# A change to a kernel

A Trainium2 kernel in Tile. Each change is traced through the code before it is run; then its result is given, and at the end why.

## The inputs

From the reference program:

~~~python
D_MODEL = 1024
BATCH = 1
SEQ = 1024
DEPTH = 1
CTX_LEN = 256
GRID_W = 64
N_HEADS = 16
N_KV_HEADS = 4
GROUP = N_HEADS // N_KV_HEADS
HEAD_DIM = D_MODEL // N_HEADS
ATTN_WIDTH = N_HEADS * HEAD_DIM
KV_WIDTH = N_KV_HEADS * HEAD_DIM
WINDOW = 128
Q_BLOCK = 128
ROPE_BASE = 10000.0
CONV_WIDTH = D_MODEL
CONV_SIZE = 3
N_EXPERTS = 16
EXPERT_FF = D_MODEL
CAPACITY_FACTOR = 2
N_MOD = 6
IN_WIDTH = ATTN_WIDTH + 2 * KV_WIDTH + 3 * CONV_WIDTH + 2 * D_MODEL
EPS = 1e-6
NEG_INF = -1e30
kernel_name = "hybrid_gated_swa_shortconv_ecmoe_dit"
_drawn_inputs = setup_inputs
def setup_inputs(seed: int = 0) -> dict:
    key = jax.random.key(seed)
    ks = jax.random.split(key, 20)
    f32 = jnp.float32
    def nrm(k, shape, scale):
        return jax.random.normal(k, shape, f32) * scale
    return {
        'x': nrm(ks[0], (BATCH, SEQ, D_MODEL), 1.0),
        'c': nrm(ks[1], (BATCH, D_MODEL), 1.0),
        'ctx': nrm(ks[2], (BATCH, CTX_LEN, D_MODEL), 1.0),
        'c_ctx': nrm(ks[3], (D_MODEL,), 1.0),
        'w_mod': nrm(ks[4], (DEPTH, D_MODEL, N_MOD * D_MODEL), 0.5 * D_MODEL ** -0.5),
        'b_mod': nrm(ks[5], (DEPTH, N_MOD * D_MODEL), 0.02),
        'norm1_g': 1.0 + nrm(ks[6], (DEPTH, D_MODEL), 0.02),
        'w_in': nrm(ks[7], (DEPTH, D_MODEL, IN_WIDTH), D_MODEL ** -0.5),
        'attn_sink': nrm(ks[8], (DEPTH, N_KV_HEADS, GROUP), 0.5),
        'conv_w': nrm(ks[9], (DEPTH, CONV_SIZE, CONV_WIDTH), CONV_SIZE ** -0.5),
        'w_proj_attn': nrm(ks[10], (DEPTH, ATTN_WIDTH, D_MODEL), ATTN_WIDTH ** -0.5),
        'w_proj_conv': nrm(ks[11], (DEPTH, CONV_WIDTH, D_MODEL), CONV_WIDTH ** -0.5),
        'w_out': nrm(ks[12], (DEPTH, D_MODEL, D_MODEL), D_MODEL ** -0.5),
        'norm2_g': 1.0 + nrm(ks[13], (DEPTH, D_MODEL), 0.02),
        'w_router': nrm(ks[14], (DEPTH, D_MODEL, N_EXPERTS), D_MODEL ** -0.5),
        'w_exp_gate': nrm(ks[15], (DEPTH, N_EXPERTS, D_MODEL, EXPERT_FF), D_MODEL ** -0.5),
        'w_exp_up': nrm(ks[16], (DEPTH, N_EXPERTS, D_MODEL, EXPERT_FF), D_MODEL ** -0.5),
        'w_exp_down': nrm(ks[17], (DEPTH, N_EXPERTS, EXPERT_FF, D_MODEL), EXPERT_FF ** -0.5),
        'final_norm_g': 1.0 + nrm(ks[18], (D_MODEL,), 0.02),
    }
def setup_inputs(seed=0):
    import zlib
    import numpy as np
    out = dict(_drawn_inputs(seed))
    spreads = {}
    factors = {'ctx': 15.206,
     'b_mod': 2.909,
     'norm1_g': 6.835,
     'attn_sink': 8.0,
     'norm2_g': 43.393,
     'final_norm_g': 8.52,
     'c_ctx': 4.507}
    for name, (base, spread) in spreads.items():
        noise = np.random.default_rng([zlib.crc32(name.encode()), seed]).standard_normal(out[name].shape)
        drawn = base * np.exp(spread * noise) if base else spread * noise
        out[name] = jnp.asarray(drawn.astype(out[name].dtype))
    for name, factor in factors.items():
        out[name] = (out[name] * factor).astype(out[name].dtype)
    return out
~~~

## The kernel

This version passes the check below. Parts that the changes do not touch are left out, as marked.

~~~python
from contextlib import ExitStack, nullcontext
import concourse.bass as bass
import concourse.tile as tile
from concourse import mybir
from concourse._compat import with_exitstack
from concourse.masks import make_identity
F32 = mybir.dt.float32
FR = mybir.dt.float32r
BF = mybir.dt.bfloat16
I32 = mybir.dt.int32
AF = mybir.ActivationFunctionType
OP = mybir.AluOpType
PSUM = bass.MemoryType.PSUM
# ... lines 14 to 22 left out
def hybrid_layer(ctx, tc, x, c, cx, c_ctx, w_mod, b_mod, norm1_g, w_in, attn_sink, conv_w,
# ... lines 24 to 30 left out
    def mm3(wh, wl, xs, first=True, last=True):
# ... lines 32 to 47 left out
    def psT():
        return ps.tile([128, 512], F32, name="psT", bufs=2)
# ... lines 50 to 132 left out
    prow = psT()
# ... lines 134 to 149 left out
    jsh = mc.tile([128, 10], I32, name="jsh")
    ksh = mc.tile([128, 8], F32, name="ksh")
    def small_tables():
# ... lines 153 to 155 left out
        nc.sync.dma_start(out=ksh, in_=rconst[:, 408:416])
        prow = psT()
# ... lines 158 to 161 left out
    def first_cols():
        prow = psT()
# ... lines 164 to 232 left out
    def turn_cols(ts, k):
        pt = psT()
        for j, t in enumerate(ts):
            nc.tensor.transpose(pt[:, j * 128:(j + 1) * 128], xts[t][:, k * 128:(k + 1) * 128], ident)
        return pt[:, 0:len(ts) * 128]
    def modulate(pt, k, dh, dl, s):
        mt = qk.tile([128, 512], F32, name="ks", bufs=2)[:, 0:pt.shape[-1]]
        A, S = mA[:, k, s:s + 1], mS[:, k, s:s + 1]
        nc.scalar.activation(out=dh, in_=pt, func=AF.Identity, scale=A, bias=S)
        if k % 2:
            nc.scalar.activation(out=mt, in_=pt, func=AF.Identity, scale=A, bias=S)
        else:
            nc.vector.tensor_scalar(mt, pt, A, S, op0=OP.mult, op1=OP.add)
        nc.vector.tensor_tensor(out=dl, in0=mt, in1=dh.bitcast(F32), op=OP.subtract)
    def modulate_part(pt, k, hf):
# ... lines 248 to 250 left out
        modulate(pt, k, X[0, k // 4, hf][:, k % 4], X[1, k // 4, hf][:, k % 4], 0)
# ... lines 252 to 331 left out
    def kv_post(pa, ci, t0):
# ... lines 333 to 352 left out
        for t in range(2):
            for hl, kx in ((0, kh), (1, kl)):
                pt = psT().bitcast(FR)
                for g in range(G):
                    nc.tensor.transpose(pt[:, g * 128:(g + 1) * 128], kx[:, t, g].rearrange("p a d -> p (a d)"), identr)
                ks = qk.tile([128, G, 128], FR, name="ks", bufs=2)
                eng = nc.vector.tensor_copy if hl else nc.scalar.copy
                eng(out=ks, in_=pt.bitcast(F32).rearrange("p (g b) -> p g b", g=G))
                nc.scalar.dma_start(out=kd[:, :, hl, (kc + t) * 128:(kc + t + 1) * 128].rearrange("g p f -> p g f"),
                                    in_=ks.bitcast(F32))
    def q_post(pa, qg, t0):
# ... lines 364 to 367 left out
        for t in range(2):
            for gg in range(2):
                pt = psT().bitcast(FR)
                for h in range(4):
                    nc.tensor.transpose(pt[:, h * 128:(h + 1) * 128],
                                        q2[:, t, gg * 4 + h].rearrange("p a d -> p (a d)"), identr)
                qs = qk.tile([128, 512], FR, name="ks",bufs=2) if gg else qk.tile([128, 512], FR, name="qs", bufs=2)
                eng = nc.vector.tensor_copy if gg else nc.scalar.copy
                eng(out=qs, in_=pt.bitcast(F32))
# ... lines 377 to 383 left out
    with tc.manual_schedule(engines={mybir.EngineType.PE, mybir.EngineType.DVE, mybir.EngineType.Activation}):
# ... lines 385 to 398 left out
        for jb in range(4):
            k = 2 * jb
            nxt = [(k + 2, 0), (k + 2, 1), (k + 3, 0), (k + 3, 1)] if jb < 3 else []
            if jb:
                mr = mod_take(jb)
                if nxt:
                    mod_split(*nxt[0])
# ... lines 406 to 417 left out
            if jb == 0:
                mod_split(*nxt[0])
            if jb:
                step(k - 1, (1,))
            for nh in nxt[1:]:
                mod_split(*nh)
            if nxt:
                wg += wgroup_split(jb + 1, wraw[jb + 1])
                if jb:
                    mod_mult(*nxt[0])
                step(k, (0, 1))
                for nh in nxt[1 if jb else 0:]:
# ... lines 430 to 486 left out
    class Unit:
# ... lines 488 to 535 left out
        def turn(self, ci):
            pt = psT()
            for h in range(4):
                nc.tensor.transpose(pt[:, h * 128:(h + 1) * 128], self.pr[h][:, ci * 128:(ci + 1) * 128], ident)
            th = at.tile([128, 512], FR, name="th", bufs=3)
            tl = at.tile([128, 512], FR, name="tl", bufs=3)
            nc.scalar.copy(out=th, in_=pt)
            nc.vector.tensor_tensor(out=tl, in0=pt, in1=th.bitcast(F32), op=OP.subtract)
# ... lines 544 to 562 left out
        add, sub = ((lambda o, a, b, op=op: nc.gpsimd.tensor_tensor(out=o, in0=a, in1=b, op=op)) for op in (OP.add, OP.subtract))
# ... lines 564 to 596 left out
    for n in range(len(order)):
        cur = units.pop(0)
        nxt = Unit(*order[n + 2]) if n + 2 < len(order) else None
        units.append(nxt)
# ... lines 601 to 603 left out
        for s in range(nch + 1):
            if s < nch:
                cur.turn(s)
            if nxt and s < 4:
                nxt.scores(s)
                if s == 3:
                    nxt.normalise()
# ... lines 611 to 660 left out
    def spread_row(dst, src):
        nc.sync.dma_start(out=dst[0:1], in_=src)
        for hf in range(2):
            hs = slice(hf * 512, hf * 512 + 512)
            pt = psT()
            nc.tensor.matmul(pt, lhsT=ones[0:1].to_broadcast([1, 128]), rhs=dst[0:1, hs], start=True, stop=True)
            nc.scalar.copy(out=dst[:, hs], in_=pt)
# ... lines 668 to 692 left out
    class Pair:
# ... lines 694 to 716 left out
        def banks(self):
            self.b = [psT(), psT(), psB(), psF()] if self.n % 2 else [psa.tile([128, 512], F32, name=f"w{c}") for c in range(4)]
# ... lines 719 to 799 left out
    takes = (("t1", (tx, "t1")), ("t3", (tx, "t3")), ("b11", (0, 0)), ("b22", (1, 1)), ("t4", (tx, "t4")), ("t2", (tx, "t2")), ("b21", (1, 0)))
# ... lines 801 to 818 left out
    def op_split(which, j):
# ... lines 820 to 823 left out
        for eng, ks in parts:
            nc.scalar.copy(out=hi[:, ks], in_=lo[:, ks].bitcast(F32))
            eng.tensor_tensor(out=lo[:, ks], in0=lo[:, ks].bitcast(F32), in1=hi[:, ks].bitcast(F32), op=OP.subtract)
# ... lines 827 to 889 left out
    for n in range(NP):
        cur.banks()
        nxt = None
# ... lines 893 to 895 left out
        for slot in range(7):
            if n in (2, 5, 8, 12) and slot == 6:
                st["row"].total([psT(), psT()] if n % 2 == 0 else [psa.tile([128, 512], F32, name=f"w{c}") for c in range(2)])
            cur.product(slot)
            if slot == 0:
# ... lines 901 to 906 left out
                if not last:
                    nxt = Pair(n + 1)
# ... lines 909 to 922 left out
            elif slot == 2:
# ... lines 924 to 932 left out
                if nxt:
                    nxt.sums13()
# ... lines 935 to 938 left out
            elif slot == 4:
# ... lines 940 to 942 left out
                if nxt:
                    nxt.split22()
# ... lines 945 to 955 left out
            elif slot == 6:
                if nxt:
                    nxt.sums24()
            for f in turn.pop(n * 7 + slot, ()):
                f()
        prev, cur = cur, nxt
# ... lines 962 to 1028 left out
    ro_cm = tc.tile_pool(name="ro", bufs=1, side="right", reuse_waits="tile")
    ro = ro_cm.__enter__()
    aff = ro.tile([128, NT, E], F32, name="aff")
    blkb = ro.tile([128, 128], BF, name="blkb")
    tri = ro.tile([128, 128], BF, name="tri")
    onesb = ro.tile([128, 128], BF, name="onesb")
    cnt8 = ro.tile([128, NT], F32, name="cnt8")
    tru = ro.tile([128, T], BF, name="tru")
    rsc = ro.tile([128, T], BF, name="rsc")
# ... lines 1038 to 1065 left out
    def turn_x1(x1t, k0, kn):
        pt = psT()[:, 0:kn * 128]
        for j in range(kn):
            nc.tensor.transpose(pt[:, j * 128:(j + 1) * 128], x1t[:, (k0 + j) * 128:(k0 + j + 1) * 128], ident)
        eng = nc.scalar.copy if k0 % 8 == 0 else nc.vector.tensor_copy
        xT = stage.tile([128, 4, 128], F32, name="gs", bufs=2)
        eng(out=xT[:, 0:kn], in_=pt.rearrange("p (a b) -> p a b", a=kn))
        return [xT[:, j] for j in range(kn)]
    def turn_split(x1t):
        lo = stage.tile([128, NK, 128], FR, name="wlo", bufs=2)
        xT = []
        for kk in (slice(0, 4), slice(4, 8)):
            pt = psT()
            for j in range(4):
                k = kk.start + j
                nc.tensor.transpose(pt[:, j * 128:(j + 1) * 128], x1t[:, k * 128:(k + 1) * 128], ident)
            ptv = pt.rearrange("p (a b) -> p a b", a=4)
# ... lines 1083 to 1087 left out
    def logits(xT):
        pl = psT()[0:2 * E, 0:128]
# ... lines 1090 to 1095 left out
    def route_turned(t, lT):
        pl = psT()[:, 0:2 * E]
# ... lines 1098 to 1102 left out
    def route(t, pl):
        sm = ro.tile([128, 2], F32, name="sm", bufs=2)
        lg = ro.tile([128, E], F32, name="lg", bufs=2)
# ... lines 1106 to 1111 left out
        rep = ro.tile([128, E, 8], F32, name="rep", bufs=2)
# ... lines 1113 to 1121 left out
    def router_row():
        pl = psT()
# ... lines 1124 to 1131 left out
    def router_spread(bc):
        pl = psT()
# ... lines 1134 to 1185 left out
    ssp = ro.tile([128, 3], F32, name="ssp")
# ... lines 1187 to 1197 left out
    def residual_part(n):
        cs, pa = parts[n], pas[n]
        nc.vector.tensor_tensor(out=pa, in0=pa, in1=g1r[:, cs], op=OP.mult)
        nc.vector.tensor_tensor(out=x1t[:, cs], in0=x1t[:, cs], in1=pa, op=OP.add)
    def square_part(n):
        nc.scalar.activation(out=pas[n], in_=x1t[:, parts[n]], func=AF.Square, accum_out=ssp[:, n:n + 1])
    sst = ss2[:, t:t + 1]
    with tc.manual_schedule(engines={mybir.EngineType.PE, mybir.EngineType.DVE, mybir.EngineType.Activation}):
        part(0, range(0, 5))
        repeat(t - 2)
        xT = turn_split(xs[t - 1])
        part(0, range(5, NK))
        residual_part(0)
        part(1, range(2))
        lT = logits(xT)
        part(1, range(2, 4))
        route_turned(t - 1, lT)
        square_part(0)
        normed(t - 1, xs.pop(t - 1))
        part(1, range(4, NK))
        xT = turn_x1(x1t, 0, 4)
        residual_part(1)
        square_part(1)
        part(2, range(3))
        pl = psT()[:, 0:E]
        route_mm(xT, pl, range(4))
        repeat(t - 1)
        cnt7 = ro.tile([128, 1], F32, name="cnt7")
        nc.vector.tensor_reduce(out=cnt7, in_=cnt8[:, 0:NT - 1], axis=mybir.AxisListType.X, op=OP.add)
        part(2, range(3, 6))
        xT += turn_x1(x1t, 4, 7 - 4)
        nc.vector.tensor_tensor(out=sst, in0=ssp[:, 0:1], in1=ssp[:, 1:2], op=OP.add)
        nc.vector.tensor_scalar(sst, sst, 1.0 / D, EPS, op0=OP.mult, op1=OP.add)
        part(2, range(6, NK))
        route_mm(xT, pl, range(4, 7))
        residual_part(2)
        square_part(2)
        xT += turn_x1(x1t, 7, 8 - 7)
        nc.vector.scalar_tensor_tensor(out=sst, in0=ssp[:, 2:3], scalar=1.0 / D, in1=sst, op0=OP.mult, op1=OP.add)
        nc.gpsimd.tensor_tensor(out=r2[:, t:t + 1], in0=sst, in1=nhalf[:, 0:1], op=OP.pow)
        route_mm(xT, pl, range(7, 8))
        route(t, pl)
        repeat(t)
    keep_x1(t, x1t)
    hx2 = raw_tile()
    nc.scalar.activation(out=hx2, in_=x1t, func=AF.Copy, scale=r2[:, t:t + 1])
    nc.gpsimd.tensor_tensor(out=hx2, in0=hx2, in1=g2nr, op=OP.mult)
    nc.gpsimd.tensor_tensor(out=hx2, in0=hx2, in1=sh2r, op=OP.add)
    nc.gpsimd.dma_start(out=hd[t * 128:(t + 1) * 128], in_=hx2)
    o_cm.__exit__(None, None, None)
    stage_cm.__exit__(None, None, None)
    mo_cm = tc.tile_pool(name="mo", bufs=1, reuse_waits="tile")
    mo = mo_cm.__enter__()
    for nm, shape in (("xeh", [128, NK, 128]), ("xel", [128, NK, 128])):
        mo.tile(shape, FR, name=nm)
    for i in range(11):
        mo.tile([128, 1024], F32, name=f"er{i}")
    unit_no = [0]
    ring = [(mp, f"mp{i}") for i in range(8)] + [(mep, f"m{a}{q}{h}") for q in range(4) for a in "hl" for h in range(2)]
    ring += [(mo, f"er{i}") for i in range(11)]
    early = ring[:22] + [(mo, nm) for nm in ("hhh", "hhl")] + ring[22:]
    mats = [(w_g, 0), (w_u, 0)]
    for e in range(E - 1):
        mats += [(w_g, e + 1), (w_u, e + 1), (w_d, e)]
    mats.append((w_d, E - 1))
    loaded = []
    def load_unit(eng):
        n = unit_no[0]
        unit_no[0] += 1
        pool, nm = early[n] if n < len(early) else ring[(n - len(early)) % len(ring)]
        raw = pool.tile([128, 1024], F32, name=nm)
        (w, e), k = mats[n // NK], n % NK
        eng.dma_start(out=raw, in_=w[e][k * 128:k * 128 + 128])
        loaded.append(raw)
    split_no = [0]
    def wunit():
        if not loaded:
            load_unit(nc.sync)
        raw = loaded.pop(0)
        split_no[0] += 1
# ... lines 1278 to 1287 stand in the diff
        if rd == 0:
            nc.vector.tensor_scalar(over, cnt8[:, NT - 1:NT], cnt7, float(CAP), op0=OP.add, op1=OP.is_ge)
        else:
            cnt = ro.tile([128, 1], F32, name="cnt", bufs=2)
# ... lines 1292 to 1304 stand in the diff
                over_base = ro.tile([128, 1], F32, name="obase", bufs=2)
                nc.vector.tensor_tensor(out=over_base, in0=base, in1=ksh[:, rd + 2:rd + 3], op=OP.add)
            else:
                pre = nxt
        else:
            inc = ro.tile([128, 1], I32, name="inc", bufs=2)
            nc.vector.tensor_scalar(inc, pj, -1.0, step_, op0=OP.add, op1=OP.mult)
            if rd < 9:
                nc.vector.tensor_tensor(out=cand, in0=inc, in1=trial, op=OP.bitwise_or)
            nc.vector.tensor_tensor(out=pre, in0=pre, in1=inc, op=OP.bitwise_or)
        if 6 <= rd < 8:
            trial = ro.tile([128, 1], I32, name="trial", bufs=2)
            nc.vector.tensor_tensor(out=trial, in0=pre, in1=jsh[:, rd + 2:rd + 3], op=OP.bitwise_or)
    tb = ro.tile([128, 128], F32, name="rep", bufs=2)
    nc.vector.tensor_copy(out=tb, in_=pre.bitcast(F32).to_broadcast([128, 128]))
    pt = psT()
    nc.tensor.transpose(pt[:, 0:128], tb, ident)
    tau = ro.tile([128, E], F32, name="tau")
    nc.vector.tensor_copy(out=tau, in_=pt[:, 0:128].rearrange("p (e j) -> p e j", j=8)[:, :, 0])
    ge = ro.tile([128, 2, NT, E], BF, name="ge")
    need = ro.tile([128, E], F32, name="need")
    pos = ro.tile([128, NT, E], F32, name="pos")
    sel = ro.tile([128, NT, E], F32, name="sel")
    posm = rp.tile([128, NT, E], BF, name="posm")
    def places(es):
        n = es.stop - es.start
        taub = tau[:, None, es].to_broadcast([128, NT, n])
        nc.vector.tensor_tensor(out=ge[:, 0, :, es], in0=aff[:, :, es], in1=taub, op=OP.is_gt)
        nc.vector.tensor_tensor(out=ge[:, 1, :, es], in0=aff[:, :, es], in1=taub, op=OP.is_equal)
        ptot = psT()[:, 0:n]
        for t in range(NT):
            nc.tensor.matmul(ptot, lhsT=onesb, rhs=ge[:, 0, t, es], start=(t == 0), stop=(t == NT - 1))
        pcu = psT()
        pvg, pve = (pcu[:, a * 128:a * 128 + NT * n].rearrange("p (t e) -> p t e", t=NT) for a in range(2))
        for a, pv in enumerate((pvg, pve)):
            nc.tensor.matmul(pv, lhsT=tri, rhs=ge[:, a, :, es], start=True, stop=False)
            for s in range(1, NT):
                nc.tensor.matmul(pv[:, s:NT], lhsT=onesb, rhs=ge[:, a, 0:NT - s, es], start=False, stop=(s == NT - 1))
        nc.vector.tensor_scalar(need[:, es], ptot, -1.0, float(CAP), op0=OP.mult, op1=OP.add)
        needb = need[:, None, es].to_broadcast([128, NT, n])
        s_, p_ = sel[:, :, es], pos[:, :, es]
        nc.vector.tensor_tensor(out=p_, in0=pve, in1=needb, op=OP.min)
        nc.vector.tensor_tensor(out=s_, in0=pve, in1=needb, op=OP.is_le)
        nc.vector.tensor_tensor(out=p_, in0=pvg, in1=p_, op=OP.add)
        nc.vector.tensor_tensor(out=s_, in0=s_, in1=ge[:, 1, :, es], op=OP.mult)
        nc.vector.tensor_tensor(out=s_, in0=s_, in1=ge[:, 0, :, es], op=OP.add)
        nc.vector.tensor_tensor(out=posm[:, :, es], in0=p_, in1=s_, op=OP.mult)
    places(slice(0, 1))
    rem = ro.tile([128, NT, E], F32, name="rep", bufs=2)
    nc.vector.tensor_copy(out=aux[:, :, :, 2], in_=aff)
    nc.vector.tensor_tensor(out=rem, in0=aff, in1=aux[:, :, :, 2], op=OP.subtract)
    nc.vector.tensor_copy(out=aux[:, :, :, 3], in_=rem)
    nc.vector.tensor_tensor(out=rem, in0=rem, in1=aux[:, :, :, 3], op=OP.subtract)
    nc.vector.tensor_copy(out=aux[:, :, :, 4], in_=rem)
    idxs = rp.tile([128, E], I32, name="idxs")
    gates = rp.tile([128, E], F32, name="gates")
    def one_hot(e):
        oneh = ro.tile([128, NT, 128], BF, name="rsc") if e == 0 else (m2 if e < 4 else mo).tile([128, NT, 128], BF, name="ye" if e < 4 else "part", bufs=1 if e < 4 else 8)
        nc.vector.tensor_tensor(out=oneh, in0=slot[:, None, :].to_broadcast([128, NT, 128]),
                                in1=posm[:, :, e:e + 1].to_broadcast([128, NT, 128]), op=OP.is_equal)
        return oneh
    def pick(es):
        pi = psT()
        for n, e in enumerate(es):
            oneh = one_hot(e)
            for t in range(NT):
                alone = es == [0]
                nc.tensor.matmul(pi[:, n * 5:n * 5 + 5], lhsT=oneh[:, t], rhs=aux[:, t, e],
                                 start=(t == 0), stop=(t == NT - 1 and not alone))
                if alone:
                    nc.tensor.matmul(pi[:, 0:1], lhsT=oneh[:, t], rhs=t128[:, t:t + 1], start=False, stop=(t == NT - 1))
        n = len(es)
        sb = mo.tile([128, 8, 5], F32, name="picked", bufs=1)[:, 0:n]
        e0 = es[0]
        piv = pi[:, 0:n * 5].rearrange("p (n a) -> p n a", a=5)
        if e0 == 0:
            nc.vector.tensor_copy(out=idxs[:, e0:e0 + 1], in_=piv[:, :, 0])
        nc.vector.tensor_copy(out=sb, in_=piv)
        if e0:
            nc.vector.scalar_tensor_tensor(out=idxs[:, e0:e0 + n], in0=sb[:, :, 1], scalar=128.0, in1=sb[:, :, 0],
                                           op0=OP.mult, op1=OP.add)
        nc.vector.tensor_tensor(out=sb[:, :, 3], in0=sb[:, :, 3], in1=sb[:, :, 4], op=OP.add)
        nc.vector.tensor_tensor(out=gates[:, e0:e0 + n], in0=sb[:, :, 2], in1=sb[:, :, 3], op=OP.add)
    def transpose_split(src, n):
        h_ = mo.tile([128, NK, 128], FR, name=n + "h", bufs=1)
        l_ = mo.tile([128, NK, 128], FR, name=n + "l", bufs=1)
        for kk in range(2):
            pt = psT()
            for j in range(4):
                k = kk * 4 + j
                nc.tensor.transpose(pt[:, j * 128:(j + 1) * 128], src[:, k * 128:(k + 1) * 128], ident)
            ks = slice(kk * 4, kk * 4 + 4)
            ptv = pt.rearrange("p (a b) -> p a b", a=4)
# ... lines 1398 to 1400 left out
    def mm_nat(outs, ah, al):
        for k in range(NK):
            hi, lo = ahead.pop(0) if ahead else wunit()
# ... lines 1404 to 1442 left out
    first = tc.manual_schedule(engines={mybir.EngineType.Pool})
# ... lines 1444 to 1461 left out
    for e in range(E):
# ... lines 1463 to 1476 left out
        if e == E - 2:
# ... lines 1478 to 1480 left out
            po = psT().bitcast(BF)
# ... lines 1482 to 1581 left out
~~~

## The check

Each version is built for the chip and then run in the instruction-level simulator with its race detector on. The run must end, and the outputs must be finite and agree with the reference within bounds. A version can fail by a data race, a semaphore race, a deadlock, NaN or inf, wrong values, a read of memory that it has not written, or a refusal by the build. The simulator fills memory that was never written with NaN and refuses most reads of bytes that still belong to an earlier tile. Tile gives a tile its slot at its first write; tiles of one tag take their slots in the order in which the code first writes them, while other ready work may be reordered; a deadlock over slots is found when the kernel is built.

## Change 1, to the kernel above

~~~diff
--- before.py
+++ after.py
@@ -1278,10 +1278,10 @@
         hi = mo.tile([128, 1024], FR, name="part", bufs=8)
         lo = mo.tile([128, 1024], FR, name="part", bufs=8)
         nc.scalar.copy(out=hi, in_=raw)
-        eng = nc.gpsimd if split_no[0] <= 4 else nc.vector
+        eng = nc.gpsimd if split_no[0] <= 3 else nc.vector
         eng.tensor_tensor(out=lo, in0=raw, in1=hi.bitcast(F32), op=OP.subtract)
         return hi, lo
-    ahead = [wunit() for k in range(4)]
+    ahead = [wunit() for k in range(3)]
     base, over_base = ksh[:, 0:1], ksh[:, 1:2]
     for rd in range(10):
         over = ro.tile([128, 1], BF, name="over", bufs=2)
@@ -1292,13 +1292,14 @@
             nc.vector.tensor_scalar(rsc, tru if rd < 4 else pair, cand.bitcast(F32), None, op0=OP.is_ge, op1=OP.add,
                                     accum_out=cnt)
             nc.vector.tensor_scalar(over, cnt, float(CAP), None, op0=OP.is_ge)
-        pj = psT()[:, 0:1]
+        pt = psT()
+        pj = pt[:, 0:1]
         nc.tensor.matmul(pj, lhsT=blkb, rhs=over, start=True, stop=True)
         step_ = float(1 << (27 - 3 * rd))
         cand = ro.tile([128, 1], I32, name="cand", bufs=2)
         if rd < 7:
             nc.vector.scalar_tensor_tensor(out=cand, in0=pj, scalar=step_, in1=base, op0=OP.mult, op1=OP.add)
-            nxt = ro.tile([128, 1], F32 if rd < 6 else I32, name="pre", bufs=2)
+            nxt = pt[:, 1:2] if rd < 6 else ro.tile([128, 1], I32, name="pre", bufs=2)
             nc.vector.scalar_tensor_tensor(out=nxt, in0=pj, scalar=step_, in1=over_base, op0=OP.mult, op1=OP.add)
             if rd < 6:
                 base = nxt
~~~

### Trace

1. The diff, hunk by hunk.
- Hunk 1a: the GpSimd threshold for the `lo` subtract in `wunit` goes from `split_no[0] <= 4` to `<= 3`. Touches tag `part` (bufs=8) in pool `mo`.
- Hunk 1b: `ahead` holds 3 split units instead of 4. Touches `part`, `loaded`, `mats`.
- Hunk 2a: the whole `psT()` tile, [128, 512] F32, one PSUM bank, bufs=2, is named `pt`; `pj` stays column 0.
- Hunk 2b: for rd < 6, `nxt` moves from SBUF tag `pre` to PSUM column `pt[:, 1:2]`. For rd = 6 it stays an I32 `pre` tile.

2. Hunk 1a and 1b, order and engine. Do the weights still arrive in order? `mm_nat` takes `ahead.pop(0) if ahead else wunit()`, and `wunit` takes `loaded.pop(0)`. For k = 0, 1, 2 the units come from `ahead`; k = 3 calls `wunit` with `split_no` becoming 4, so `nc.vector` does the subtract. `raw`, `hi`, `lo` are SBUF tiles, legal for VectorE. Unit order is 0, 1, 2, 3 as before.

3. Hunk 1b, slots of `part`. Three units take 6 of 8 slots where four took 8. `one_hot` uses `part` only for e >= 4. The calls of `pick` and `mm_nat` in lines 1404 to 1581 are left out, so the interleaving there cannot be traced. The printed lines show less held before the search loop, not more.

4. Hunk 2b, lifetime of the PSUM tile. Call the tile of round r P_r; its slot alternates, P_r and P_r+2 needing the same rotation of 2.
- rd = 0: matmul writes P0 column 0; VectorE reads it with `base = ksh[:, 0:1]`, writes `nxt` into P0 column 1, and `over_base = base + ksh[:, 2:3]` reads P0 column 1.
- rd = 1: matmul writes P1; the `cand` line reads P1 column 0 and P0 column 1. That is P0's last read.
- rd = 2: P2 needs P0's slot, released after the `cand` line of rd = 1, which `over` of rd = 2 depends on anyway.
- rd = 6: reads P6 and P5; `nxt` is SBUF again. rd = 7 to 9 read only their own `pj`.
At most two `psT` tiles are live within the loop, so these lines form no slot cycle.

5. Who writes column 1 before it is read? `scalar_tensor_tensor(out=nxt, ...)` in the same round, before the `over_base` line and before the next round's `cand`. The write is F32, a 4-byte dtype, which PSUM accepts from VectorE. The `start=True` matmul comes earlier and clears bits, not data. No unwritten read arises.

6. Bank conflicts. The matmul of round r+1 writes P_r+1 while VectorE may still touch P_r; two live tiles sit in different banks. Within P_r the matmul write and the VectorE accesses are on one tile and tracked as dependencies. Tag `pre` now gets one tile, at rd = 6, updated in place afterwards.

7. Operand legality, line by line, in round order.
- `nxt` line: `in0=pj` in PSUM, `in1=over_base` in SBUF (`ksh[:, 1:2]`, later `obase`), immediate scalar. One PSUM tensor input.
- `over_base` line: `in0=base` in PSUM, `in1=ksh[...]` in SBUF. One PSUM tensor input.
- `cand` line: `scalar_tensor_tensor(out=cand, in0=pj, scalar=step_, in1=base, ...)`. At rd = 0 `base` is `ksh[:, 0:1]`, SBUF. After `base = nxt` it is `pt[:, 1:2]`. At rd = 1 to 6, `in0` is P_r column 0 and `in1` is P_r-1 column 1: both PSUM.

8. Is that pair allowed? The Trainium skill, page PSUM — Partial Sum Buffer, states that a VectorE instruction may take at most one tensor input from PSUM, and that the chip, given two, reads the second as zeros without error. Pointer scalars are exempt, but `base` is passed as `in1`, a tensor stream, and the `scalar` is the immediate `step_`. Different banks give no exemption. The line breaks a hardware operand rule in six rounds.

9. What would follow if such an instruction ran with zeros? At rd = 1, `cand = pj * 2^24` loses the prefix from round 0. The candidate bit patterns become far too small, so `is_ge` counts too many tokens, `over` turns on wrongly, and `pre`, then `tau`, are wrong. With a wrong `tau`, `places` selects wrong tokens and `pick` yields wrong indices. Where the rule is enforced in the build, the Trainium skill does not say.

10. Weighing. Steps 2 to 6 close on printed lines, apart from the unprinted use of `part`. The fault in step 8 is static, present on every schedule, and first appears when the rd = 1 `cand` instruction is emitted, before anything runs. An operand combination that the hardware rules forbid is expected to be refused at build; wrong values from the zeroed `base` rank second. The forecast is a refusal by the build.

Verdict before the run: the build refuses it (chance of passing: 7 in 100).

### Result

The version was refused by the build.

~~~text
ValueError: I-10845: both tensor inputs of this Vector instruction are in PSUM, and the engine takes the second as zeros. Copy one of them to SBUF first
  line 1580, in kernel: r = _run(nc, [arrays], core_ids=[0])
~~~

## Trying a fix

Step 8 found this fault: I-10845 names a Vector instruction with both tensor inputs in PSUM, which is the `cand` line from rd = 1 on, with `in0=pj` and `in1=base`. The repair must supply `base` from SBUF, as a copy of `nxt` in tag `pre`.

~~~diff
--- before.py
+++ after.py
@@ -1303,5 +1303,6 @@
             nc.vector.scalar_tensor_tensor(out=nxt, in0=pj, scalar=step_, in1=over_base, op0=OP.mult, op1=OP.add)
             if rd < 6:
-                base = nxt
+                base = ro.tile([128, 1], F32, name="pre", bufs=2)
+                nc.vector.tensor_copy(out=base, in_=nxt)
                 over_base = ro.tile([128, 1], F32, name="obase", bufs=2)
                 nc.vector.tensor_tensor(out=over_base, in0=base, in1=ksh[:, rd + 2:rd + 3], op=OP.add)
~~~

Every `cand` line now takes only `pj` from PSUM; `over_base` takes both inputs from SBUF. The F32 copy is exact. Tag `pre` again gets seven tiles over its 2 slots, in the order of the passing kernel, and P_r is last read by its own round. The remaining risk is `ahead` with 3 units, whose later use of `part` is not printed; with two slots fewer held, it weighs little. Chance of passing: 86 in 100.

The patched version passed the check.

The run confirms that the build accepts the patched version and that its outputs pass, simulated only and not run on a chip. The patch cures the fault; it adds six copies and gives up keeping `base` in PSUM, while `nxt` stays there. Writing `nxt` straight into the `pre` tile, as the passing kernel does, would also do. That the repair must supply `base` from SBUF is too strong: a `tensor_scalar` on `pj`, with `step_` as immediate and `base` as pointer scalar, would also keep the rule, because pointer scalars do not count; it was not run. "Every `cand` line" is too wide: at rd = 7 and 8 `cand` is written from `in0=inc`, `in1=trial`, with no PSUM input.

## Why change 1 failed

The rule that decides comes from the message and agrees with the Trainium skill, page PSUM — Partial Sum Buffer: a VectorE instruction may take at most one tensor input from PSUM. The `cand` line also stands in the passing kernel. There `base` was always SBUF, first `ksh[:, 0:1]` and then a `pre` tile of pool `ro`, so `pj` was the line's only PSUM input. The message names the instruction only as I-10845, not by its line or round. The patch that passed changes only where `base` lies, and the `cand` line is the only one that reads `base` beside a second PSUM tensor; rd = 1 is the first round in which it does.

On a chip. The build refuses this version, so no program exists and nothing reaches a chip.

The trace in hindsight. Steps 7 and 8 decided it: they followed `base = nxt` into `in1` of the `cand` line, counted rd = 1 to 6 as six rounds, and ruled out the pointer-scalar exemption. Step 3 stopped at left-out calls of `pick` and `mm_nat`; the patched version keeps `range(3)` and `<= 3`, so those two edits pass the check together. It also keeps the write of `nxt` into `pt[:, 1:2]`, which steps 5 and 6 argued for. The read of P_r-1 in the next round, which step 4 traced, is gone with the patch, so no run tested it. Step 9's open question is settled: the build enforces the rule. Its chain of wrong values was never run.

To carry over. When a change moves a loop-carried value from SBUF into PSUM, follow its name into the next trip and count the PSUM tensor inputs of every VectorE instruction that reads it, unchanged lines included; at most one is allowed.
